# A change to a kernel

A Trainium2 kernel in raw Bass. Each change is traced through the code before it is run; then its result is given, and at the end why.

## The inputs

From the reference program:

~~~python
D_MODEL = 1024
BATCH = 1
SEQ = 1024
DEPTH = 2
DEC_BATCH = 8
DEC_SEQ = 8
PAST_LEN = 1024
PAGE_SIZE = 128
N_SB_LAYERS = (DEPTH + 1) // 2
N_RET_LAYERS = DEPTH // 2
H_A = 8
HD_A = 64
W_A = H_A * HD_A
SB_BIAS_INIT = -6.0
H_B = 4
DK_B = 128
DV_B = 128
F_B = H_B * DK_B
W_B = H_B * DV_B
H_C = 4
DK_C = 256
DV_C = 512
QK_C = H_C * DK_C
W_C = H_C * DV_C
W_EVEN_IN = 4 * W_A + 2 * F_B + 2 * W_B
W_EVEN_MIX = W_A + W_B
W_ODD_IN = 2 * QK_C + 2 * W_C
SPLITS_EVEN = (W_A, 2 * W_A, 3 * W_A, 4 * W_A, 4 * W_A + F_B, 4 * W_A + 2 * F_B, 4 * W_A + 2 * F_B + W_B)
SPLITS_ODD = (QK_C, 2 * QK_C, 2 * QK_C + W_C)
Q_BLOCK = 128
HGRN_CHUNK = 64
RET_CHUNK = 128
ROPE_BASE = 10000.0
NORM_EPS = 1e-6
kernel_name = 'stickbreak_hgrn2_retention_decoder_step'
_drawn_inputs = setup_inputs
def setup_inputs(seed: int = 0) -> dict:
    key = jax.random.key(seed)
    ks = jax.random.split(key, 17)
    f32 = jnp.float32
    n_pages = PAST_LEN // PAGE_SIZE
    n_used = DEC_BATCH * n_pages
    n_pool = (5 * n_used + 3) // 4
    nrm = jax.random.normal
    x_prompt = nrm(ks[0], (BATCH, SEQ, D_MODEL), f32)
    x_sample = nrm(ks[1], (DEC_BATCH, DEC_SEQ, D_MODEL), f32)
    cache_k = nrm(ks[2], (N_SB_LAYERS, n_pool, PAGE_SIZE, H_A, HD_A), f32)
    cache_v = nrm(ks[3], (N_SB_LAYERS, n_pool, PAGE_SIZE, H_A, HD_A), f32)
    page_table = jax.random.permutation(ks[4], n_pool)[:n_used].reshape(DEC_BATCH, n_pages).astype(jnp.int32)
    state_hgrn = 0.5 * nrm(ks[5], (N_SB_LAYERS, DEC_BATCH, H_B, DK_B, DV_B), f32)
    state_ret = 0.5 * nrm(ks[6], (N_RET_LAYERS, DEC_BATCH, H_C, DK_C, DV_C), f32)
    norm_g = 1.0 + 0.1 * nrm(ks[7], (DEPTH, D_MODEL), f32)
    w_in_even = nrm(ks[8], (N_SB_LAYERS, D_MODEL, W_EVEN_IN), f32) * D_MODEL ** -0.5
    w_out_even = nrm(ks[9], (N_SB_LAYERS, W_EVEN_MIX, D_MODEL), f32) * W_EVEN_MIX ** -0.5
    q_norm_g = 1.0 + 0.1 * nrm(ks[10], (N_SB_LAYERS, HD_A), f32)
    k_norm_g = 1.0 + 0.1 * nrm(ks[11], (N_SB_LAYERS, HD_A), f32)
    sb_logit_bias = SB_BIAS_INIT + 0.1 * nrm(ks[16], (N_SB_LAYERS, H_A), f32)
    hgrn_lower_bounds = 0.5 * nrm(ks[12], (N_SB_LAYERS + 1, F_B), f32)
    hgrn_out_norm_g = 1.0 + 0.1 * nrm(ks[13], (N_SB_LAYERS, DV_B), f32)
    w_in_odd = nrm(ks[14], (N_RET_LAYERS, D_MODEL, W_ODD_IN), f32) * D_MODEL ** -0.5
    w_out_odd = nrm(ks[15], (N_RET_LAYERS, W_C, D_MODEL), f32) * W_C ** -0.5
    return {'x_prompt': x_prompt, 'x_sample': x_sample, 'cache_k': cache_k, 'cache_v': cache_v,
            'page_table': page_table, 'state_hgrn': state_hgrn, 'state_ret': state_ret,
            'norm_g': norm_g, 'w_in_even': w_in_even, 'w_out_even': w_out_even,
            'q_norm_g': q_norm_g, 'k_norm_g': k_norm_g, 'sb_logit_bias': sb_logit_bias,
            'hgrn_lower_bounds': hgrn_lower_bounds,
            'hgrn_out_norm_g': hgrn_out_norm_g, 'w_in_odd': w_in_odd, 'w_out_odd': w_out_odd}
def setup_inputs(seed=0):
    import zlib
    import numpy as np
    out = dict(_drawn_inputs(seed))
    spreads = {}
    factors = {'q_norm_g': 64.0, 'sb_logit_bias': 64.0, 'cache_k': 8.0, 'cache_v': 8.0}
    for name, (base, spread) in spreads.items():
        noise = np.random.default_rng([zlib.crc32(name.encode()), seed]).standard_normal(out[name].shape)
        drawn = base * np.exp(spread * noise) if base else spread * noise
        out[name] = __import__('jax').numpy.asarray(drawn.astype(out[name].dtype))
    for name, factor in factors.items():
        out[name] = (out[name] * factor).astype(out[name].dtype)
    return out
~~~

## The kernel

This version passes the check below. Parts that the changes do not touch are left out, as marked.

~~~python
from contextlib import ExitStack, contextmanager
from dataclasses import dataclass
import numpy as np
import concourse.bass as bass
from concourse import mybir
F32 = mybir.dt.float32
F32R = mybir.dt.float32r
I32 = mybir.dt.int32
ACT = mybir.ActivationFunctionType
ALU = mybir.AluOpType
AX_X = mybir.AxisListType.X
P = 128
D = 1024
KD = D // P
TP = 1024
NS, LS = 8, 8
TS = NS * LS
T = TP + TS
NT = TP // P + 1
HA, DA = 8, 64
WA = HA * DA
HB, DB = 4, 128
WB = HB * DB
HC, DK, DV = 4, 256, 512
# ... lines 25 to 44 left out
def by_head(x):
    full = x.rearrange("f t -> (f t)")
    nr = x.shape[0] // (HC * P)
    prompt = full[0:x.shape[0] * TP].rearrange("(h p c r t) -> h p c r t", p=P, h=HC, r=nr, t=P)
# ... lines 49 to 60 left out
NX = 4
LEFT_FM = 16 * (3 * 4 + 8) // 2 + 16
_held = {}
@dataclass
class OutFirst:
    mix_fm: object
    weight: object
# ... lines 68 to 77 stand in the diff
        self.qk_in, self.v_in = [sem(f"qk_in{i}") for i in range(self.NQ)], [sem(f"v_in{i}") for i in range(self.NV)]
        self.smp_qk, self.smp_v, self.raw_in = sem("smp_qk"), sem("smp_v"), [sem(f"raw_in{r}") for r in range(DV // P)]
# ... lines 80 to 86 stand in the diff
    def in_retention(self):
        qk, v = DK // P * P, DV
        steps = lambda x: x.rearrange("p (n j t) -> p n j t", n=self.NQ, t=P)
        q, k = steps(self.at(0, 3 * qk)), steps(self.at(3 * qk, 3 * qk))
        v = self.at(6 * qk, 3 * DV).rearrange("p (n v) -> p n v", n=self.NV)
# ... lines 92 to 98 stand in the diff
        return q, k, v, decay, q_dec, ident, scm, v_s, s1, qd, qd_s
    def load(self, sp):
        q_fm, k_fm, v_tm, tables, weight = self.of
        q, k, v, decay, q_dec, ident, _, v_s, s1, _, _ = self.in_retention()
# ... lines 103 to 105 left out
        for n in range(3):
            for dst, src in ((q, q_fm), (k, k_fm)):
                sp.dma_start(dst[:, n], by_head(src)[0][0, :, n]).then_inc(self.qk_in[n], 16)
            sp.dma_start(v[:, n], v_tm[n * P:n * P + P, 0:DV]).then_inc(self.v_in[n], 16)
            if n == 0:
                for dst, src in zip(self.samples(s1), (q_fm, k_fm)):
                    sp.dma_start(dst, by_head(src)[1].rearrange("h p j t -> p h j t")).then_inc(self.smp_qk, 16)
                sp.dma_start(v_s, v_tm[TP:T].rearrange("t (h n) -> t h n", n=DV)).then_inc(self.smp_v, 16)
        sp.dma_start(flat(q_dec), tables[:, 5 * P:9 * P]).then_inc(self.q_dec_in, 16)
        for r in range(2):
            sp.dma_start(self.raw[:, r, :], weight[r * P:r * P + P, :]).then_inc(self.raw_in[r], 16)
    def samples(self, s1):
        return (s1[:, j, :].rearrange("p (h j t) -> p h j t", h=HC, t=TS) for j in range(2))
def project_in(nc, tag, *args):
    _held[tag] = args
def project_in_now(nc, tag, ahead, x_of, gain_dram, weight, segments, consts, qk_gain_dram=None):
    with nc.cleanup_on_exit(), ExitStack() as ctx:
# ... lines 123 to 129 stand in the diff
        h_lo = sb("h_lo", [P, KD, T], F32R)
        nx = NX if even else 2
        x_in = ahead.x_in if even else ahead.in_projection()[3]
# ... lines 133 to 136 left out
        gain = sb("gain", [P, KD])
# ... lines 138 to 144 left out
        if even:
            stage_fm, negative = ahead.stage_fm, _held["negative"]
# ... lines 147 to 154 left out
        else:
# ... lines 156 to 158 left out
            flat = lambda x: x.rearrange("p s c n -> p (s c n)").rearrange("p (c n) -> p c n", n=D)
            stage_tm = shared[:, 0:ntm].rearrange("p (s n) -> p s n", s=NSTAGE)
            rot = shared[:, ntm:ntm + nrot].rearrange("p (s n) -> p s n", s=4)
            mix = shared[:, 0:2 * KD * P].rearrange("p (s c n) -> p s c n", s=2, c=KD)
# ... lines 163 to 177 stand in the diff
        turned, hi_done, lo_done = sem("turned"), sem("hi"), sem("lo")
        raw_in = [sem("raw0"), sem("raw1")]
# ... lines 180 to 184 left out
        left_tm = [sem(f"left_tm{i}") for i in range(NSTAGE)] if even else ahead.left_tm
        left_fm = ahead.left_fm if even else [sem("left_fm0"), sem("left_fm1")]
# ... lines 187 to 190 left out
        NCONST = 16 * (4 if even else 2)
# ... lines 192 to 206 left out
        def split_by(c):
            return (odd_split if c % 2 else even_split), c // 2 + 1
        def o_bank(t, n):
            return bank[2 * (t % 3) + n]
# ... lines 211 to 219 left out
        def _(sp):
            def load_consts():
                sp.dma_start(ident[:], consts["ident"]).then_inc(const_in, 16)
                sp.dma_start(gain[:], gain_dram, allow_slow_non_contiguous=True).then_inc(const_in, 16)
            def load_raw(b, half):
                sp.dma_start(raw[:, half, :, :], w_rows[:, 4 * half:4 * half + 4, b * WBLK:(b + 1) * WBLK]).then_inc(raw_in[half], 16)
            if even:
                load_consts()
                for i in range(2):
                    sp.dma_start(qk_gain[:, i, :], qk_gain_dram[i].to_broadcast([P, DA])).then_inc(const_in, 16)
# ... lines 230 to 236 left out
                        sp.wait_ge(w_split, t - 2)
                        load_raw(1, t - 3)
# ... lines 239 to 257 stand in the diff
                sp.dma_start(sin, consts["sin"]).then_inc(table_in, 16)
                for half in range(2):
# ... lines 260 to 282 left out
        def _(pool):
            def split_slot(turn_of_slots, slot):
                for half in range(2):
# ... lines 286 to 292 left out
                    nc.gpsimd.tensor_tensor(lo, r, hi.bitcast(F32), ALU.subtract).then_inc(w_split, 1)
            def load_residual(t):
                if t >= 2:
                    pool.wait_ge(y_left[t % 2], 16 * (t // 2))
                    pool.wait_ge(turned, 2 * (t - 2) + 2)
                pool.dma_start(x_in[0:rows_of(t), t % 2, :], out.x_of(t)).then_inc(res_in[t % 2], 16)
# ... lines 299 to 306 stand in the diff
                    nc.gpsimd.tensor_copy(hi, r).then_inc(odd_hi, 1)
                    pool.wait_ge(odd_hi, c // 2 + 1)
                    nc.gpsimd.tensor_tensor(ow_lo[:, c, :], r, hi.bitcast(F32), ALU.subtract).then_inc(odd_split, 1)
                for t in range(2, NT):
                    load_residual(t)
                for slot in range(NSLOT):
                    if slot < NSLOT - 1:
                        pool.wait_ge(chunk_used, 2 * slot + 2)
                    else:
                        pool.wait_ge(o_full, NT)
# ... lines 317 to 323 left out
        def _(pe):
# ... lines 325 to 348 left out
            def unit(kind, at, it, sub, u):
# ... lines 350 to 355 left out
                if kind in BY_TOKEN:
                    t = tile_of(kind, u)
                    tok = slice(t * P, t * P + P)
# ... lines 359 to 365 left out
                else:
# ... lines 367 to 370 left out
                    cols = slice(f * P, f * P + P)
                    ops = [(w, h) for c in range(KD)
                           for h, w in parts((h_hi[:, c, g0:g0 + gn], h_lo[:, c, g0:g0 + gn]),
                                             (w_hi[:, 2 * pair + s, c, cols], w_lo[:, 2 * pair + s, c, cols]))]
# ... lines 375 to 381 stand in the diff
            early_units = UNITS[first] if first in BY_TOKEN else UNITS[first] // 2
            def chunk(t, c):
                hi, lo = m_hi[:, t % 2, c, :], m_lo[:, t % 2, c, :]
                ops = ((hi, ow_hi), (hi, ow_lo), (lo, ow_hi)) if t < NT - 1 else ((hi, ow_hi), (hi, ow_lo))
                for j, (m, w) in enumerate(ops):
                    for n in range(2):
                        mm = pe.matmul(o_bank(t, n)[:], m, w[:, c, n * 512:n * 512 + 512],
# ... lines 389 to 404 stand in the diff
                for t in range(2, NT - 2):
                    first_chunk(t)
                    for c in range(KD):
# ... lines 408 to 410 left out
                    mm.then_inc(o_full, 1)
                    if t == 2:
                        transpose_tile(1)
                for t in range(NT - 2, NT):
                    first_chunk(t)
                    for c in range(KD):
                        mm = chunk(t, c)
                        if t == NT - 1:
                            mm.then_inc(o_full if c == KD - 1 else chunk_used, 1)
# ... lines 420 to 458 left out
        def _(act):
# ... lines 460 to 469 left out
            def act_unit(kind, place, at, it, sub, u):
# ... lines 471 to 527 left out
                if kind == "rotary" and j == 5:
# ... lines 529 to 531 left out
                    prompt, sample = by_head(whole)
                    for part in range(2):
                        act.dma_start(prompt[head, :, :, part],
                                      stage_rot[:, s, part, 0:TP].rearrange("p (c t) -> p c t", t=P)).then_inc(left_fm[s], 16)
                    act.dma_start(sample[head], stage_rot[:, s, :, TP:T]).then_inc(left_fm[s], 16)
            def norm(t):
# ... lines 538 to 545 left out
                nc.scalar.activation(std[0:r, t:t + 1], ssum[0:r, t:t + 1], ACT.Sqrt,
                                     bias=eps[0:r, :], scale=1.0 / D).then_inc(std_done, 1)
            def cast(t):
                cast_hi(t, 0)
# ... lines 550 to 559 stand in the diff
            def store(t):
                act.wait_ge(added, t + 1)
                act.dma_start(out.y_of(t), x_in[0:rows_of(t), t % 2, :]).then_inc(y_left[t % 2], 16)
            act.wait_ge(eps_set, 1)
            if even:
                act.wait_ge(const_in, NCONST)
                for t in range(NT):
                    norm(t)
                    if t >= 1:
# ... lines 569 to 578 stand in the diff
                split_hi(3)
                for t in range(2):
# ... lines 581 to 611 left out
        def _(dve):
# ... lines 613 to 629 left out
            def dve_unit(kind, at, it, sub, u, norm_segments):
# ... lines 631 to 665 left out
                elif j % 2 == 1:
# ... lines 667 to 680 left out
                    dve.tensor_tensor(stage_rot[:, s, 0, g0:g0 + gn], rot[:, 0, 0:gn], rot[:, 2, 0:gn], ALU.subtract).then_inc(staged, 1)
                    dve.tensor_tensor(stage_rot[:, s, 1, g0:g0 + gn], rot[:, 3, 0:gn], rot[:, 1, 0:gn], ALU.add).then_inc(staged, 1)
            def scale(t):
# ... lines 684 to 689 left out
                dve.tensor_scalar(diag[0:r, t % 2, :], ident[0:r, :], rstd[0:r, t:t + 1], None, ALU.mult).then_inc(diag_done, 1)
            def split_lo(t):
# ... lines 692 to 701 stand in the diff
                dve.wait_ge(o_full, t + 1)
                dve.wait_ge(res_in[t % 2], 16 * (t // 2) + 16)
# ... lines 704 to 711 left out
            if even:
                dve.wait_ge(const_in, NCONST)
                for t in range(NT):
                    scale(t)
                    if t >= 1:
# ... lines 717 to 726 stand in the diff
                for t in range(2):
                    add(t)
                    scale(t)
                split_lo(3)
# ... lines 731 to 752 left out
class Pages:
    def __init__(self, nc, ctx, cache_k, cache_v, page_table):
        sb = lambda n, s, d=F32: ctx.enter_context(nc.sbuf_tensor(n, s, d))
        self.NU = 2 * NPAGE
        self.table = sb("page_table", [1, NS * NPAGE], I32)
        self.k = [sb(f"k_page{i}", [P, self.NU, WA]) for i in range(2)]
        self.v = [sb(f"v_page{i}", [P, self.NU, WA]) for i in range(2)]
        self.table_in = nc.alloc_semaphore("table_in")
        self.k_in = [[nc.alloc_semaphore(f"k_in{i}{g}") for g in range(NPAGE)] for i in range(2)]
        self.v_in = [nc.alloc_semaphore(f"v_in{i}") for i in range(2)]
        self.page_table = page_table
        self.cache_k, self.cache_v = (c.rearrange("g t h d -> g t (h d)") for c in (cache_k, cache_v))
# ... lines 765 to 775 left out
class FirstHead:
    NM = 7
# ... lines 778 to 784 stand in the diff
        self.v_prompt = self.place[:, 2 * TP:3 * TP].rearrange("p (c n) -> p c n", n=P)
        self.ident, self.tri, self.upper = (self.place[:, 3 * TP + i * P:3 * TP + (i + 1) * P] for i in range(3))
        self.biases = self.place[:, 3 * TP + 3 * P:3 * TP + 3 * P + HA]
        self.qk_samples = self.place[0:TS, 4 * TP:4 * TP + 2 * WA].rearrange("t (i n) -> t i n", i=2)
        self.mix_samples = self.place[:, 5 * T:5 * T + WA // P * TS].rearrange("p (c t) -> p c t", t=TS)
# ... lines 790 to 797 stand in the diff
        self.of = q_fm, sig_fm, neg_fm, bounds, masks
    def load_prompt(self, sp, q_tm, k_tm, v_tm, bias_dram, consts):
        tiles = lambda x: x[0:TP].rearrange("(t p) n -> p t n", p=P)[:, :, 0:P]
        for i, x in enumerate((q_tm, k_tm)):
            sp.dma_start(self.qk_prompt[:, i], tiles(x)).then_inc(self.qk_load, 16)
        for dst, src in ((self.ident, consts["ident"]), (self.tri, consts["tri"]), (self.upper, consts["mask"]),
                         (self.biases, bias_dram.to_broadcast([P, HA]))):
            sp.dma_start(dst, src).then_inc(self.table_in, 16)
# ... lines 806 to 812 stand in the diff
        for g in range(4):
            sp.dma_start(self.mask[32 * g:32 * g + 32, :, :], masks[0:32, 2:8, 0:32]).then_inc(self.mask_in, 16)
# ... lines 815 to 818 left out
        at, n = 0, T
# ... lines 820 to 823 left out
    def products(self, nc, pool, h, q, f, qd, e):
        nc.gpsimd.tensor_tensor(qd, q, f, ALU.mult).then_inc(self.qd_done, 1)
# ... lines 826 to 831 left out
def attend(nc, *args):
    _held["attend"] = args
def attend_now(nc, first, q_tm, k_prompt, v_prompt, k_samples, v_samples, gate_fm, bias_dram, cache_k, cache_v, page_table, mix_fm, consts):
    with nc.cleanup_on_exit(), ExitStack() as ctx:
        pages = Pages(nc, ctx, cache_k, cache_v, page_table)
        attend_prompt(nc, q_tm, k_prompt, v_prompt, k_samples, gate_fm, bias_dram, mix_fm, consts, pages, first)
        attend_samples(nc, q_tm, k_samples, v_samples, gate_fm, bias_dram, mix_fm, consts, pages, first)
def attend_prompt(nc, q_tm, k_tm, v_tm, k_samples, gate_fm, bias_dram, mix_fm, consts, pages, first):
    with nc.cleanup_on_exit(), ExitStack() as ctx:
        sb = lambda n, s, d=F32: ctx.enter_context(nc.sbuf_tensor(f"ap_{n}", s, d))
        sem = lambda n: nc.alloc_semaphore(f"ap_{n}")
        NQ = 512
        NZ, NX, ND, NW = 6, 6, 5, 3
# ... lines 845 to 847 left out
        later, at, spot = pages.v[1][:].rearrange("p u n -> p (u n)"), 0, []
# ... lines 849 to 851 left out
        v_odd, gate, w, sums = spot
        w, sums = (x.rearrange("p (x n) -> p x n", n=NQ) for x in (w, sums))
        ident, tri, mask, biases, qk_in = first.ident, first.tri, first.upper, first.biases, first.qk_prompt
# ... lines 855 to 867 left out
        const_in, gate_load = first.table_in, sem("gate_load")
# ... lines 869 to 875 left out
        mixed, mix_left = sem("mixed"), first.mix_left
# ... lines 877 to 1084 left out
def attend_samples(nc, q_tm, k_tm, v_tm, gate_fm, bias_dram, mix_fm, consts, pages, first):
    with nc.cleanup_on_exit(), ExitStack() as ctx:
        sb = lambda n, s, d=F32: ctx.enter_context(nc.sbuf_tensor(f"as_{n}", s, d))
        sem = lambda n: nc.alloc_semaphore(f"as_{n}")
        ps = lambda n, s: ctx.enter_context(nc.psum_tensor(f"as_{n}", s, F32))
        HP = HA // 2
# ... lines 1091 to 1098 left out
        mask, sel, own = sb("mask", [P, LS]), sb("sel", [P, 2 * LS]), sb("own", [P, WA])
# ... lines 1100 to 1104 left out
        gate, mix = sb("gate", [P, HP, TS]), first.mix_samples
# ... lines 1106 to 1114 left out
        first_in, const_in = sem("first_in"), sem("const_in")
# ... lines 1116 to 1124 left out
        outputs, mined, mix_left = sem("outputs"), sem("mined"), first.mix_left
        block = ctx.enter_context(nc.Block())
        NFIRST, NCONST = 16 * 3, 16 * 5
# ... lines 1128 to 1311 left out
        def _(dve):
# ... lines 1313 to 1363 left out
            for it in range(NTURN):
# ... lines 1365 to 1386 left out
                    pass
                finish(it, 0)
# ... lines 1389 to 1403 stand in the diff
        four = lambda n, s: [sb(f"{n}{h}", s) for h in range(HB)]
        sem = lambda n: nc.alloc_semaphore(f"hg_{n}")
        ps = lambda n, s: ctx.enter_context(nc.psum_tensor(f"hg_{n}", s, F32))
        NM, NCH, NG = first.NM, TP // P, 2
        NLEV, NPICK, NSAMPLE, APART = NM + 1, 6, 4, 4
# ... lines 1409 to 1415 left out
        gain, eps = sb("gain", [P, 1]), sb("eps", [P, 1])
        rest_of = lambda n, x: [x] + [sb(f"{n}{h}", [P, T]) for h in range(1, HB)]
        f, k, q, qd, e = (rest_of(n, x) for n, x in (("f", first.f), ("k", first.k), ("q", first.q), ("qd", first.qd), ("e", first.e)))
        v, gate, s0 = four("v", [P, NT, P]), four("gate", [P, T]), four("s0", [P, NS, P])
# ... lines 1420 to 1422 left out
        state = sb("state", [P, NCH + 1, P])
# ... lines 1424 to 1430 stand in the diff
        v_in, gate_in, s0_in = ([sem(f"{n}{h}") for h in range(HB)] for n in ("v_in", "g_in", "s_in"))
# ... lines 1432 to 1434 left out
        turned, held, updates, updates_s, state_done = sem("turned"), sem("held"), sem("updates"), sem("updates_s"), sem("state")
# ... lines 1436 to 1442 stand in the diff
        nth = {x: i for i, x in enumerate(order)}
        nth_pick = {x: i for i, x in enumerate(x for x in order if x[1] < NPICK)}
        nth_move = {(h, i - 1): n for n, (h, i) in enumerate(x for x in order if x[1] >= 1)}
# ... lines 1446 to 1472 left out
        def _(sp):
            rows = lambda h: slice(h * P, h * P + P)
            for h in range(HB):
                if h:
                    sp.dma_start(f[h][:], sig_fm[rows(h), :]).then_inc(sig_in[h], 16)
                    sp.dma_start(k[h][:], neg_fm[rows(h), :]).then_inc(neg_in[h], 16)
                    sp.dma_start(q[h][:], q_fm[rows(h), :]).then_inc(q_in[h], 16)
                if h == 1:
                    for dst, src in ((ident[:], consts["ident"]), (own[:], consts["own"]), (ones[:], consts["ones"])):
                        sp.dma_start(dst, src).then_inc(const_in, 16)
                    sp.dma_start(gain[:], out_gain.rearrange("(k a) -> k a", a=1), allow_slow_non_contiguous=True).then_inc(const_in, 16)
            for h in range(HB):
                sp.dma_start(v[h][:, 0:NT - 1, :], v_tm[0:TP, rows(h)].rearrange("(c p) n -> p c n", p=P)).then_inc(v_in[h], 16)
                sp.dma_start(v[h][0:TS, NT - 1, :], v_tm[TP:T, rows(h)]).then_inc(v_in[h], 16)
                sp.dma_start(s0[h][:], state_in[:, h].rearrange("b k v -> k b v")).then_inc(s0_in[h], 16)
                sp.dma_start(gate[h][:], gate_fm[rows(h), :]).then_inc(gate_in[h], 16)
            for h in range(HB):
                out = mix_fm[WA + h * P:WA + h * P + P, :]
                sp.wait_ge(state_done, NCH * (h + 1))
                sp.dma_start(state_prompt[h], state[:, NCH, :]).then_inc(state_left, 16)
# ... lines 1493 to 1503 stand in the diff
        def _(pool):
            def level(h, i):
                if i == 0 and h + 1 < HB:
# ... lines 1507 to 1512 left out
            def rest(h):
                pool.wait_ge(v_in[h], 32)
                if h == 0:
                    pool.wait_ge(const_in, NCONST)
# ... lines 1517 to 1529 left out
        def _(act):
# ... lines 1531 to 1545 left out
            def squares(h, g):
                src, _, tok = outputs_of(g)
# ... lines 1548 to 1551 left out
            def scales(h, g):
                _, total, tok = outputs_of(g)
# ... lines 1554 to 1592 left out
        def _(dve):
# ... lines 1594 to 1604 left out
            def pick(h, i):
                n = nth_pick[h, i]
                mask = first.mask[:, NPICK - 1 - i, :]
# ... lines 1608 to 1611 left out
                dve.copy_predicated(picks[h][:, 0:NCH, :], mask.unsqueeze(1).to_broadcast([P, NCH, 32]), near[n % 2][:, 0:NCH, :]).then_inc(picked, 1)
# ... lines 1613 to 1617 left out
            def finish(h, g):
                src, _, tok = outputs_of(g)
                n = tok.stop - tok.start
                dve.wait_ge(rs_done, 3 * h + g + 1)
# ... lines 1622 to 1628 stand in the diff
                for c in range(4 * g, 4 * g + 4):
                    u = o[g][:, c % 4, :]
                    if c == 0:
                        dve.tensor_copy(state[:, 1, :], u).then_inc(state_done, 1)
                    else:
                        dve.wait_ge(state_done, NCH * h + c)
                        dve.scalar_tensor_tensor(state[:, c + 1, :], state[:, c, :], ends[:, c:c + 1], u, ALU.mult, ALU.add).then_inc(state_done, 1)
            def states_s(h, g):
                dve.wait_ge(dec_done, h + 1)
                dve.wait_ge(updates_s, NG * h + g + 1)
# ... lines 1639 to 1667 left out
        def _(pe):
            def level(h, i):
# ... lines 1670 to 1678 left out
                if i < NPICK:
# ... lines 1680 to 1682 left out
                    for c in range(NCH + 1 if i < NSAMPLE else NCH):
                        for g in range(4 if c < NCH else 2):
                            tok = slice(c * P + 32 * g, c * P + 32 * g + 32)
# ... lines 1686 to 1701 left out
            def sums(h, g):
                _, total, tok = outputs_of(g)
                pe.wait_ge(sq_done, 3 * h + g + 1)
                pe.matmul(total, ones[:], sq[g % 2][:, 0:tok.stop - tok.start], start=True, stop=True).then_inc(sum_done, 1)
            def rest(h):
# ... lines 1707 to 1739 left out
                for c in range(NCH):
                    if c % 4 == 0:
                        pe.wait_ge(state_done, NCH * h + c + 4)
                    tok = slice(c * P, c * P + P)
# ... lines 1744 to 1762 left out
                mm.then_inc(o_done, 1)
                yield
                sums(h, NG)
            run(level, rest)
def project_out(nc, tag, mix_fm, weight, x_of, y_of):
    if tag == "out0":
# ... lines 1769 to 1776 stand in the diff
    _held["retention"] = args
def retention_out(nc, ahead, q_fm, k_fm, v_tm, g_tm, state_in, state_prompt, state_samples, mix_fm, consts, weight, x_of, y_of):
    with nc.cleanup_on_exit(), ExitStack() as ctx:
        sb = lambda n, s, d=F32: ctx.enter_context(nc.sbuf_tensor(f"rt_{n}", s, d))
        sem = lambda n: nc.alloc_semaphore(f"rt_{n}")
        ps = lambda n, s: ctx.enter_context(nc.psum_tensor(f"rt_{n}", s, F32))
        NCH, J, R = TP // P, DK // P, DV // P
# ... lines 1784 to 1786 left out
        NQ, NV = ahead.NQ, ahead.NV
# ... lines 1788 to 1797 left out
        q, k, v, decay, q_dec, ident, scm, v_s, s1_odd, qd, qd_s = ahead.in_retention()
# ... lines 1799 to 1812 left out
        m_hi, m_lo = sb("m_hi", [P, 2, R, P], F32R), sb("m_lo", [P, 2, R, P], F32R)
# ... lines 1814 to 1823 left out
        table_in, const_in, smp_qk, smp_v, stacked = ahead.table_in, sem("const_in"), ahead.smp_qk, ahead.smp_v, [sem(f"stacked{s}") for s in range(NS)]
# ... lines 1825 to 1835 left out
        o_done, u_done, us_done = sem("o"), sem("u"), sem("us")
        sq_done, ln_done, rs_done, gated, state_done, s1_done = (sem(n) for n in ("sq", "ln", "rs", "gated", "state", "s1"))
        tr_done, m_rounded, m_split = sem("tr"), sem("m_rounded"), sem("m_split")
# ... lines 1839 to 1841 left out
        state_left, y_left = sem("state_left"), sem("y_left")
# ... lines 1843 to 1964 left out
        def _(pool):
            def split_weights(h):
                for r in range(1, R, 2):
                    pool.wait_ge(w_rounded, R * h + r + 1)
                    nc.gpsimd.tensor_tensor(w_lo[:, r, :], raw_of(h, r), w_hi[:, r, :].bitcast(F32), ALU.subtract).then_inc(w_split_p, 1)
# ... lines 1970 to 2008 left out
        def _(pe):
# ... lines 2010 to 2023 left out
            def turn_out(m):
# ... lines 2025 to 2027 left out
                for r in range(R):
                    part = og[:, m % 2, r * P:r * P + P]
# ... lines 2030 to 2179 left out
            def round_weights(h):
                for r in range(R):
                    if h and r < R - 1:
                        act.wait_ge(w_used, (R - 1) * (h - 1) + r + 1)
                    elif h:
                        act.wait_ge(full, 2 * out_of[h - 1, NCH - 1] + 2)
                    act.wait_ge(raw_in[r], 16 * (h + 1))
                    nc.scalar.copy(w_hi[:, r, :], raw_of(h, r)).then_inc(w_rounded, 1)
# ... lines 2188 to 2251 left out
            def split_weights(h):
                for r in range(0, R, 2):
                    dve.wait_ge(w_rounded, R * h + r + 1)
                    dve.tensor_tensor(w_lo[:, r, :], raw_of(h, r), w_hi[:, r, :].bitcast(F32), ALU.subtract).then_inc(w_split_d, 1)
# ... lines 2256 to 2378 left out
def build(nc, a, o, consts):
    dram = lambda n, s: nc.dram_tensor(n, s, F32).ap()
    q_tm = dram("q_tm", (T, WA))
# ... lines 2382 to 2384 left out
    k_p, v_p, k_s, v_s = (tm2(o[n]) for n in ("k_prompt", "v_prompt", "k_sample", "v_sample"))
# ... lines 2386 to 2406 left out
    project_out(nc, "out0", mix0, a["w_out_even"][0], tile(x_p, x_s), tile(y1, y1[TP:T]))
    q1_fm, k1_fm = dram("q1_fm", (HC * DK, T)), dram("k1_fm", (HC * DK, T))
    v1_tm, g1_tm = dram("v1_tm", (T, WC)), dram("g1_tm", (T, WC))
    def head_fm(x, first=0):
# ... lines 2411 to 2422 left out
    consts = {n[6:]: nc.dram_tensor(n, v.shape, mybir.dt.from_np(v.dtype), kind="ExternalInput").ap()
              for n, v in arrays.items() if n.startswith("table_")}
# ... lines 2425 to 2438 left out
~~~

## The check

Each version is built for the chip and then run in the instruction-level simulator with its race detector on. The run must end, and the outputs must be finite and agree with the reference within bounds. A version can fail by a data race, a semaphore race, a deadlock, NaN or inf, wrong values, a read of memory that it has not written, or a refusal by the build. The simulator fills memory that was never written with NaN and refuses most reads of bytes that still belong to an earlier tile. The race detector takes semaphore waits and drains, with what follows from them, as order. Queue order serves between TensorE's matmuls and transposes, except in the row-tile case below; on another engine it does not order a compute instruction's write after an earlier compute instruction's read, whatever the distance. It also counts as data races, when nothing orders them, two engines on one PSUM bank and 32-partition quadrant, reads included; two matmuls from different row tiles of one tiling mode into one bank and quadrant; and two Pool instructions in which different Q7 cores both read or both write the same 16 partitions, the cores being counted from each operand's start partition. A wait on an engine's compute instruction covers its earlier compute instructions. Most reads of SBUF or PSUM bytes last written under another tensor's name are refused, padding included.

## Change 1, to the kernel above

~~~diff
--- before.py
+++ after.py
@@ -68,10 +68,19 @@
     x_of: object
     y_of: object
 class Ahead:
-    N, NQ, NV = 4 * T + 2 * T + 2 * D, 3, 3
-    def __init__(self, nc, ctx, q_fm, k_fm, v_tm, tables, weight):
+    NA, NB, NQ, NV = 4 * T + 2 * T, 2 * D, 3, 3
+    NRAW = KD // 2
+    def __init__(self, nc, ctx, part, q_fm, k_fm, v_tm, tables, weight, out):
         sem = lambda n: nc.alloc_semaphore(f"ahead_{n}")
-        self.place = ctx.enter_context(nc.sbuf_tensor("ahead_place", [P, self.N], F32))
+        self.part = part, ctx.enter_context(nc.sbuf_tensor("ahead_place", [P, self.NB], F32))
+        self.out = out
+        self.oraw = self.at(0, self.NRAW * D).rearrange("p (c n) -> p c n", n=D)
+        self.mix = self.at(4 * D, 2 * KD * P).rearrange("p (s c n) -> p s c n", s=2, c=KD)
+        self.mix_last, self.mix_samples = self.at(self.NA + D, TP), self.at(self.NA - TS, TS)
+        self.oraw_in, self.mix_in = [sem(f"oraw{i}") for i in range(self.NRAW)], [sem(f"mix{i}") for i in range(2)]
+        self.mix_left = sem("mix_left")
+        self.mix_cols = out.mix_fm.rearrange("(c p) t -> p c t", p=P)
+        self.out_rows = out.weight.rearrange("(c p) n -> p c n", p=P)
         self.k_dec = ctx.enter_context(nc.sbuf_tensor("ahead_k_dec", [P, HC], F32))
         self.raw = ctx.enter_context(nc.sbuf_tensor("ahead_raw", [P, 2, D], F32))
         self.table_in, self.q_dec_in = sem("table_in"), sem("q_dec_in")
@@ -80,7 +89,14 @@
         self.left_tm = [sem(f"left_tm{i}") for i in range(NSTAGE)]
         self.of = q_fm, k_fm, v_tm, tables, weight
     def at(self, first, n):
-        return self.place[:, first:first + n]
+        part, first = (self.part[1], first - self.NA) if first >= self.NA else (self.part[0], first)
+        return part[:, first:first + n]
+    def load_weights(self, sp):
+        for c in range(self.NRAW):
+            sp.dma_start(self.oraw[:, c, :], self.out_rows[:, c, :]).then_inc(self.oraw_in[c], 16)
+    def load_mixes(self, sp):
+        for t in range(2):
+            sp.dma_start(self.mix[:, t, 0:KD - 1, :], self.mix_cols[:, 0:KD - 1, t * P:t * P + P]).then_inc(self.mix_in[t], 16)
     def in_projection(self):
         stage_rot = self.at(0, 4 * T).rearrange("p (s a t) -> p s a t", s=2, a=2)
         return stage_rot, self.at(4 * T, T), self.at(5 * T, T), self.at(6 * T, 2 * D).rearrange("p (s n) -> p s n", s=2)
@@ -92,7 +108,7 @@
         per_head = lambda x: x.rearrange("p (h t) -> p h t", h=HC)
         decay, q_dec = per_head(self.at(3072, 512)), per_head(self.at(3584, 512))
         ident, scm = self.at(6400, P), self.at(4096, 2 * P).rearrange("p (i n) -> p i n", i=2)
-        v_s = self.place[0:TS, 4352:6400].rearrange("t (h v) -> t h v", h=HC)
+        v_s = self.at(4352, 2048)[0:TS].rearrange("t (h v) -> t h v", h=HC)
         s1 = self.at(7552, 2 * DV).rearrange("p (j v) -> p j v", v=DV)
         qd = self.at(6528, 512).rearrange("p (i j t) -> p i j t", i=2, t=P)
         qd_s = self.at(7040, 512).rearrange("p (h j t) -> p h j t", h=HC, t=TS)
@@ -123,7 +139,7 @@
         sb = lambda n, s, d=F32: ctx.enter_context(nc.sbuf_tensor(f"{tag}_{n}", s, d))
         sem = lambda n: nc.alloc_semaphore(f"{tag}_{n}")
         even = tag == "even"
-        out = None if even else OutFirst(*_held.pop("out0"))
+        out = None if even else ahead.out
         bank = [ctx.enter_context(nc.psum_tensor(f"{tag}_bank{i}", [P, 512], F32)) for i in range(NBANK)]
         turn = [ctx.enter_context(nc.psum_tensor(f"{tag}_turn{i}", [P, 4, P], F32)) for i in range(2)]
         h_hi = sb("h_hi", [P, KD, T + TS], F32R)
@@ -163,15 +179,16 @@
             m_hi, m_lo = sb("m_hi", [P, 2, KD, P], F32R), sb("m_lo", [P, 2, KD, P], F32R)
             square, lower = stage_rot[:, 0, 0, 0:D], x_in[0:TS, 0, 0:2 * WBLK]
             ow_hi, ow_lo = flat(w_hi[:]), flat(w_lo[:])
-            oraw = ahead.at(0, KD // 2 * D).rearrange("p (c n) -> p c n", n=D)
-            NRAW = KD // 2
-            oraw_in = [sem(f"oraw{i}") for i in range(NRAW)]
+            oraw, oraw_in, NRAW = ahead.oraw, ahead.oraw_in, ahead.NRAW
             mix_in, res_in, y_left = ([sem(f"{n}{i}") for i in range(2)] for n in ("mix", "res", "y_left"))
             even_hi, even_split, odd_hi, odd_split = sem("even_hi"), sem("even_split"), sem("odd_hi"), sem("odd_split")
+            zero_hi = sem("zero_hi")
             m_hi_done, m_split = sem("m_hi"), sem("m_split")
+            first_hi, first_split, parts_of_mix = sem("first_hi"), sem("first_split"), (slice(0, 4), slice(4, KD - 1), slice(KD - 1, KD))
             o_full, added, summed, chunk_used, table_in = sem("o_full"), sem("added"), sem("summed"), sem("chunk_used"), sem("table_in")
-            mix_cols = out.mix_fm.rearrange("(c p) t -> p c t", p=P)
-            ow_rows = out.weight.rearrange("(c p) n -> p c n", p=P)
+            mix_cols, ow_rows = ahead.mix_cols, ahead.out_rows
+            def first_mixes(cs):
+                return ahead.mix_last.rearrange("p (t n) -> p t n", n=P)[:, 0:2].unsqueeze(2) if cs.stop == KD else ahead.mix[:, :, cs, :]
         const_in = sem("const_in")
         x_load = [sem(f"x_load{i}") for i in range(nx)]
         sumsq_done, std_done, rstd_done, diag_done = sem("sumsq"), sem("std"), sem("rstd"), sem("diag")
@@ -239,19 +256,20 @@
             else:
                 def load_mix(t):
                     r = rows_of(t)
-                    if t >= 2:
-                        sp.wait_ge(m_split, t - 1)
+                    if t >= 4:
+                        sp.wait_ge(m_split, t - 3)
                     sp.dma_start(mix[:, t % 2, :, 0:r], mix_cols[:, :, t * P:t * P + r]).then_inc(mix_in[t % 2], 16)
-                for c in range(KD):
-                    if c >= NRAW:
-                        sp.wait_ge(*split_by(c - NRAW))
+                load_consts()
+                for c in range(NRAW, KD):
+                    sp.wait_ge(*split_by(c - NRAW))
                     sp.dma_start(oraw[:, c % NRAW, :], ow_rows[:, c, :]).then_inc(oraw_in[c % NRAW], 16)
-                    if c < 2:
-                        load_mix(c)
-                    if c == 2:
-                        load_consts()
+                    if c == NRAW + 1:
+                        sp.wait_ge(ahead.mix_left, 32 * HB)
+                        for t in range(2, 4):
+                            load_mix(t)
                 for t in range(2, NT):
-                    load_mix(t)
+                    if t >= 4:
+                        load_mix(t)
                     if t in (3, 4):
                         load_raw(0, t - 3)
                 sp.dma_start(cos, consts["cos"]).then_inc(table_in, 16)
@@ -299,8 +317,12 @@
             pool.sem_inc(w_used, 2)
             if not even:
                 for c in range(1, KD, 2):
-                    if c < 4:
-                        load_residual(c // 2)
+                    if c == 1:
+                        load_residual(0)
+                    if c == 5:
+                        pool.wait_ge(ahead.mix_left, 32 * HB)
+                        pool.wait_ge(first_split, 3)
+                        load_residual(1)
                     r, hi = oraw[:, c % NRAW, :], ow_hi[:, c, :]
                     pool.wait_ge(oraw_in[c % NRAW], 16 * (c // NRAW) + 16)
                     pool.sem_inc(w_at_hand, 1)
@@ -375,7 +397,6 @@
                 product(out, ops, u == 0)
             for by in (True, False):
                 pe.sem_inc(free[by], NBANK)
-            pe.wait_ge(const_in, NCONST)
             first, first_n, _, first_at = next(starts())
             assert first_n == 1
             early = 0
@@ -389,16 +410,26 @@
                                        start=(c == 0 and j == 0), stop=(c == KD - 1 and j == len(ops) - 1))
                 return mm
             def first_chunk(t):
-                pe.wait_ge(m_split, t + 1)
+                pe.wait_ge(m_split, t - 1)
                 if t >= 3:
                     pe.wait_ge(added, t - 2)
+            def begin_tiles():
+                for hi_part, w, done, first_of in ((m_hi, ow_hi, (zero_hi, 1), True), (m_lo, ow_hi, (first_split, 1), False),
+                                                   (m_hi, ow_lo, (even_split, 1), False)):
+                    if first_of:
+                        pe.wait_ge(first_hi, 1)
+                    pe.wait_ge(*done)
+                    for t in range(2):
+                        for n in range(2):
+                            pe.matmul(o_bank(t, n)[:], hi_part[:, t, 0, :], w[:, 0, n * 512:n * 512 + 512], start=first_of, stop=False)
             def project_tiles():
-                for c in range(KD):
+                begin_tiles()
+                for c in range(1, KD):
+                    pe.wait_ge(*split_by(c))
+                    for i, cs in enumerate(parts_of_mix):
+                        if c == cs.start:
+                            pe.wait_ge(first_split, i + 1)
                     for t in range(2):
-                        if c == 0:
-                            first_chunk(t)
-                        if t == 0:
-                            pe.wait_ge(*split_by(c))
                         mm = chunk(t, c)
                         if c == KD - 1:
                             mm.then_inc(o_full, 1)
@@ -550,10 +581,14 @@
                 cast_hi(t, 1)
             def split_hi(t):
                 r = rows_of(t)
-                act.wait_ge(mix_in[t % 2], 16 * (t // 2) + 16)
-                if t >= 2:
-                    act.wait_ge(o_full, t - 1)
+                act.wait_ge(mix_in[t % 2], 16 * (t // 2))
+                act.wait_ge(o_full, t - 1)
                 nc.scalar.copy(m_hi[:, t % 2, :, 0:r], mix[:, t % 2, :, 0:r]).then_inc(m_hi_done, 1)
+            def split_first_hi(i):
+                if i == 0:
+                    for x in ahead.mix_in:
+                        act.wait_ge(x, 16)
+                nc.scalar.copy(m_hi[:, :, parts_of_mix[i], :], first_mixes(parts_of_mix[i])).then_inc(first_hi, 1)
             def round_weights(c):
                 act.wait_ge(oraw_in[c % NRAW], 16 * (c // NRAW) + 16)
                 nc.scalar.copy(ow_hi[:, c, :], oraw[:, c % NRAW, :]).then_inc(even_hi, 1)
@@ -569,10 +604,11 @@
                         cast(t - 1)
                 cast(NT - 1)
             else:
-                split_hi(0)
-                round_weights(0)
-                split_hi(1)
-                for c in range(2, KD, 2):
+                split_first_hi(0)
+                round_weights(2)
+                split_first_hi(1)
+                split_first_hi(2)
+                for c in range(4, KD, 2):
                     round_weights(c)
                 act.wait_ge(const_in, NCONST)
                 split_hi(2)
@@ -692,10 +728,14 @@
                 r = rows_of(t)
                 hi = m_hi[:, t % 2, :, 0:r]
                 lo = m_lo[:, t % 2, :, :] if r == P else m_hi[:, t % 2, :, r:2 * r]
-                dve.wait_ge(m_hi_done, t + 1)
+                dve.wait_ge(m_hi_done, t - 1)
                 dve.tensor_tensor(lo, mix[:, t % 2, :, 0:r], hi.bitcast(F32), ALU.subtract).then_inc(m_split, 1)
+            def split_first_lo(i):
+                cs = parts_of_mix[i]
+                dve.wait_ge(first_hi, i + 1)
+                dve.tensor_tensor(m_lo[:, :, cs, :], first_mixes(cs), m_hi[:, :, cs, :].bitcast(F32), ALU.subtract).then_inc(first_split, 1)
             def split_weights(c):
-                dve.wait_ge(even_hi, c // 2 + 1)
+                dve.wait_ge(*((even_hi, c // 2) if c else (zero_hi, 1)))
                 dve.tensor_tensor(ow_lo[:, c, :], oraw[:, c % NRAW, :], ow_hi[:, c, :].bitcast(F32), ALU.subtract).then_inc(even_split, 1)
             def add(t):
                 r = rows_of(t)
@@ -717,10 +757,14 @@
                         gain_and_split(t - 1)
                 gain_and_split(NT - 1)
             else:
-                split_lo(0)
+                dve.wait_ge(oraw_in[0], 16)
+                dve.tensor_copy(ow_hi[:, 0, :], oraw[:, 0, :]).then_inc(zero_hi, 1)
+                split_first_lo(0)
                 split_weights(0)
-                split_lo(1)
-                for c in range(2, KD, 2):
+                split_weights(2)
+                split_first_lo(1)
+                split_first_lo(2)
+                for c in range(4, KD, 2):
                     split_weights(c)
                 dve.wait_ge(const_in, NCONST)
                 split_lo(2)
@@ -778,7 +822,7 @@
     def __init__(self, nc, ctx, q_fm, sig_fm, neg_fm, bounds, masks):
         sb = lambda n, s, d=F32: ctx.enter_context(nc.sbuf_tensor(f"first_{n}", s, d))
         sem = lambda n: nc.alloc_semaphore(f"first_{n}")
-        self.place = sb("place", [P, NX * D + 2 * T])
+        self.place = sb("place", [P, Ahead.NA])
         self.x_in = self.place[:, 0:NX * D].rearrange("p (s n) -> p s n", s=NX)
         self.stage_fm = self.place[:, NX * D:NX * D + 2 * T].rearrange("p (s t) -> p s t", s=2)
         self.qk_prompt = self.place[:, 0:2 * TP].rearrange("p (a c n) -> p a c n", a=2, c=TP // P)
@@ -790,8 +834,10 @@
         self.left_fm, self.v_load = ([sem(f"{n}{i}") for i in range(2)] for n in ("left_fm", "v_load"))
         self.table_in, self.qk_load, self.samples_in, self.mix_left = (sem(n) for n in ("table_in", "qk_load", "samples_in", "mix_left"))
         self.f, self.k, self.q, self.qd, self.e = (self.place[:, i * T:(i + 1) * T] for i in range(5))
-        self.mask = sb("mask", [P, 6, 32], I32)
-        self.ab, self.diff, self.half = sb("ab", [P, 2, HB]), sb("diff", [P, 2, HB]), sb("half", [P, 2, HB])
+        at = NX * D + 2 * D
+        self.mask = self.place[:, at:at + 6 * 32].bitcast(I32).rearrange("p (l n) -> p l n", l=6)
+        self.ab, self.diff, self.half = (self.place[:, at + 6 * 32 + i * 2 * HB:at + 6 * 32 + (i + 1) * 2 * HB].rearrange("p (e h) -> p e h", e=2)
+                                         for i in range(3))
         self.lb, self.om = self.half[:, 0, :], self.half[:, 1, :]
         self.ab_in, self.f_in, self.k_in, self.q_in, self.mask_in = (sem(n) for n in ("ab_in", "f_in", "k_in", "q_in", "mask_in"))
         self.prep, self.f_done, self.k_done, self.qd_done, self.e_done = sem("prep"), sem("f"), sem("k"), sem("qd"), sem("e")
@@ -806,7 +852,7 @@
         sp.dma_start(self.v_prompt, tiles(v_tm)).then_inc(self.v_load[0], 16)
     def load(self, sp):
         q_fm, sig_fm, neg_fm, bounds, masks = self.of
-        sp.dma_start(self.ab[:], bounds.rearrange("e (h k) -> k e h", k=P), allow_slow_non_contiguous=True).then_inc(self.ab_in, 16)
+        sp.dma_start(self.ab, bounds.rearrange("e (h k) -> k e h", k=P), allow_slow_non_contiguous=True).then_inc(self.ab_in, 16)
         sp.dma_start(self.f, sig_fm[0:P, :]).then_inc(self.f_in, 16)
         sp.dma_start(self.k, neg_fm[0:P, :]).then_inc(self.k_in, 16)
         sp.dma_start(self.q, q_fm[0:P, :]).then_inc(self.q_in, 16)
@@ -1389,15 +1435,8 @@
                 copy_weights(it, 1)
                 finish(it, 1)
 def hgrn(nc, q_fm, sig_fm, v_tm, gate_fm, bounds, out_gain, state_in, state_prompt, state_samples, mix_fm, consts):
-    neg_fm = _held["negative"] = nc.dram_tensor("sig_neg_fm", (WB, T), F32).ap()
-    q_tm, k_tm, v_attend, _, _, _, bias_dram, *_ = _held["attend"]
-    _held["prompt"] = q_tm, k_tm, v_attend, bias_dram
-    with nc.cleanup_on_exit(), ExitStack() as ctx:
-        first = FirstHead(nc, ctx, q_fm, sig_fm, neg_fm, bounds, consts["level_mask"])
-        project_in_now(nc, "even", first, *_held.pop("even"))
-        attend_now(nc, first, *_held.pop("attend"))
-        hgrn_now(nc, first, q_fm, sig_fm, neg_fm, v_tm, gate_fm, out_gain, state_in, state_prompt, state_samples, mix_fm, consts)
-def hgrn_now(nc, first, q_fm, sig_fm, neg_fm, v_tm, gate_fm, out_gain, state_in, state_prompt, state_samples, mix_fm, consts):
+    _held["hgrn"] = q_fm, sig_fm, v_tm, gate_fm, bounds, out_gain, state_in, state_prompt, state_samples, mix_fm, consts
+def hgrn_now(nc, first, ahead, q_fm, sig_fm, neg_fm, v_tm, gate_fm, out_gain, state_in, state_prompt, state_samples, mix_fm, consts):
     with nc.cleanup_on_exit(), ExitStack() as ctx:
         sb = lambda n, s, d=F32: ctx.enter_context(nc.sbuf_tensor(f"hg_{n}", s, d))
         two = lambda n, s: [sb(f"{n}{i}", s) for i in range(2)]
@@ -1424,7 +1463,7 @@
         vx = sb("vx", [TS, NS, P])
         s1, s_dec = sb("s1", [P, NS, P]), sb("s_dec", [P, NS, P])
         sq, rs = two("sq", [P, 4 * P]), two("rs", [P, 4 * P])
-        on, mix = sb("on", [P, 4 * P]), sb("mix", [P, T])
+        on, mix, mix_s = sb("on", [P, 4 * P]), ahead.mix_last, ahead.mix_samples
         const_in, eps_set, cleared, zeroed = sem("const_in"), sem("eps_set"), sem("cleared"), sem("zeroed")
         sig_in, neg_in = ([None] + [sem(f"{n}{h}") for h in range(1, HB)] for n in ("sig_in", "neg_in"))
         q_in = [first.q_in] + [sem(f"q_in{h}") for h in range(1, HB)]
@@ -1436,7 +1475,7 @@
         vx_done, dec_done, s1_done, s_left = sem("vx"), sem("dec"), sem("s1"), sem("s_left")
         o_done, sq_done, sum_done, ln_done, rs_done, on_done, mixed = (
             sem("o"), sem("sq"), sem("sum"), sem("ln"), sem("rs"), sem("on"), sem("mixed"))
-        mix_left, state_left = sem("mix_left"), sem("state_left")
+        mix_left, state_left = ahead.mix_left, sem("state_left")
         block = ctx.enter_context(nc.Block())
         NCONST = 16 * 4
         order = [(h, s - APART * h) for s in range(APART * (HB - 1) + NLEV) for h in range(HB) if 0 <= s - APART * h < NLEV]
@@ -1493,11 +1532,17 @@
                 sp.wait_ge(s1_done, NG * (h + 1))
                 sp.dma_start(state_samples[:, h].rearrange("b k v -> k b v"), s1[:]).then_inc(s_left, 16)
                 sp.wait_ge(mixed, 3 * h + 2)
-                sp.dma_start(out[:, 0:TP], mix[:, 0:TP]).then_inc(mix_left, 16)
+                sp.dma_start(out[:, 0:TP], mix).then_inc(mix_left, 16)
                 sp.wait_ge(mixed, 3 * h + 3)
-                sp.dma_start(out[:, TP:T], mix[:, TP:T]).then_inc(mix_left, 16)
-            sp.wait_ge(mix_left, 32 * HB)
-            sp.wait_ge(first.mix_left, 16 * (HA // 2 + 1))
+                sp.dma_start(out[:, TP:T], mix_s).then_inc(mix_left, 16)
+                if h == 1:
+                    sp.wait_ge(o_done, 3)
+                    sp.wait_ge(dec_done, 1)
+                    ahead.load_weights(sp)
+                if h == HB - 2:
+                    sp.wait_ge(mix_left, 32 * (HB - 1))
+                    sp.wait_ge(first.mix_left, 16 * (HA // 2 + 1))
+                    ahead.load_mixes(sp)
             sp.wait_ge(state_left, 16 * HB)
             sp.wait_ge(s_left, 16 * HB)
         @block.gpsimd
@@ -1622,7 +1667,7 @@
                 dve.wait_ge(mixed, 3 * h + g)
                 dve.tensor_tensor(on[:, 0:n], src, rs[g % 2][:, 0:n], ALU.mult).then_inc(on_done, 1)
                 dve.wait_ge(on_done, 3 * h + g + 1)
-                dve.scalar_tensor_tensor(mix[:, tok], on[:, 0:n], gain[:, 0:1], gate[h][:, tok], ALU.mult, ALU.mult).then_inc(mixed, 1)
+                dve.scalar_tensor_tensor(mix[:, tok] if g < NG else mix_s, on[:, 0:n], gain[:, 0:1], gate[h][:, tok], ALU.mult, ALU.mult).then_inc(mixed, 1)
             def states(h, g):
                 ends = first.blocks(f[h], e[h], NM)
                 dve.wait_ge(updates, NG * h + g + 1)
@@ -1769,8 +1814,16 @@
         _held["out0"] = (mix_fm, weight, x_of, y_of)
         return
     q_fm, k_fm, v_tm, *_, consts = args = _held.pop("retention")
+    q_hg, sig_fm, v_hg, gate_hg, bounds, *rest_hg = _held.pop("hgrn")
+    neg_fm = _held["negative"] = nc.dram_tensor("sig_neg_fm", (WB, T), F32).ap()
+    q_tm, k_tm, v_attend, _, _, _, bias_dram, *_ = _held["attend"]
+    _held["prompt"] = q_tm, k_tm, v_attend, bias_dram
     with nc.cleanup_on_exit(), ExitStack() as ctx:
-        ahead = Ahead(nc, ctx, q_fm, k_fm, v_tm, consts["ret_p"], weight)
+        first = FirstHead(nc, ctx, q_hg, sig_fm, neg_fm, bounds, consts["level_mask"])
+        project_in_now(nc, "even", first, *_held.pop("even"))
+        attend_now(nc, first, *_held.pop("attend"))
+        ahead = Ahead(nc, ctx, first.place, q_fm, k_fm, v_tm, consts["ret_p"], weight, OutFirst(*_held.pop("out0")))
+        hgrn_now(nc, first, ahead, q_hg, sig_fm, neg_fm, v_hg, gate_hg, *rest_hg)
         project_in_now(nc, "odd", ahead, *_held.pop("odd"))
         retention_out(nc, ahead, *args, weight, x_of, y_of)
 def retention(nc, *args):
~~~

### Trace

1. Inventory, in diff order.
 - `Ahead`: the area becomes part 0 (`first.place`, `NA`) and part 1 (`ahead_place`, `NB`). New views are `oraw`, `mix`, `mix_last`, `mix_samples`; new semaphores are `oraw_in`, `mix_in`, `mix_left`. `load_weights` and `load_mixes` are new, and `v_s` goes through `at`.
 - Odd projection: it takes `out`, `oraw` and `oraw_in` from `ahead`, and adds `zero_hi`, `first_hi`, `first_split`, `parts_of_mix`.
 - SP: constants come first, weight chunks 4..7 follow, and tiles 2, 3 load after `mix_left`.
 - Pool: residual 1 moves to c == 5.
 - PE: the `const_in` wait goes, and `begin_tiles` issues chunk 0.
 - ACT/DVE: tiles 0, 1 are split in three parts, and DVE rounds weight chunk 0.
 - `FirstHead`: `place` grows; mask, ab, diff and half move into it.
 - hgrn: it is postponed to `project_out`; its mix lives in `ahead`; prefetches are issued at h == 1 and h == 2.

2. Layout. T = 1088, so NA = 6528 and NB = 2048. Their sum 8576 equals the old `4*T + 2*T + 2*D`. The `at` calls must not straddle 6528: `at(4352, 2048)` ends at 6400, `at(6400, P)` ends at 6528, `at(5*T, T)` ends at 6528. `at(6528, 512)`, `at(7040, 512)` and `at(7552, 1024)` become part 1 columns 0, 512 and 1024..2048. All fit.

3. Part 0 in hgrn. f, k, q, qd, e of head 0 cover 0..5440. `first.mix_samples` is 5440..5696, mask 6144..6336, ab/diff/half 6336..6360, and `ahead.mix_samples` 6464..6528. `oraw` is 0..4096 and `ahead.mix` is 4096..6144. The mask and lb/om, which head 3 may still need, are untouched by either prefetch.

4. Does the mask clash with `stage_fm`? `stage_fm` is 4096..6272, so mask bytes 6144..6272 lie on slot 1's tail. The even projection's stores read that slot. `first.load` writes f at column 0 over `qk_prompt`, so it belongs after the prompt attention. The tail of e and `mix_samples` already lie in slot 1 (5184..6272) and need those same stores finished. The exact `left_fm` wait is left out, so the printed lines show no new hazard, though the ordering line is unseen.

5. Is `load_weights` early at h == 1? It overwrites f, k, q and most of qd of head 0. SP has by then passed `state_done` >= 16, `s1_done` >= 4 and `mixed` >= 6, then `o_done` >= 3 and `dec_done` >= 1. All three outputs of head 0 have been normalised and its states computed, so every consumer of these arrays has finished through the chain. Heads 1..3 have separate tensors by `rest_of`.

6. `load_mixes` at h == 2 covers chunks 0..6. Chunks 4, 5, 6 are hgrn heads 0, 1, 2; `mix_left` >= 96 is exactly their six stores, head 3's not being issued yet. Chunks 0..3 need `first.mix_left` >= 80, which is waited. That wait also frees `first.mix_samples`; e[0] is dead by step 5. Chunk 7 never comes from DRAM for tiles 0, 1: it is read from `mix_last`, head 3's final product, shape [P,2,1,P], matching `m_hi[:, :, 7:8, :]`.

7. The end wait on `mix_left` was removed. The stores of head 3 may be in flight when the block ends, but their sources (`mix_last`, `mix_samples`) and their semaphore belong to the outer scope. Readers of chunk 7 in DRAM begin with `load_mix(2)`, after SP's `mix_left` >= 128. The later `sin` load over 6464..6528 follows the same wait. Residual 1 overwrites part 1 columns 1024..2048, which is `mix_last`; Pool waits `mix_left` 128 and `first_split` 3, and DVE reached 3 only after `first_hi` 3. Both the DMA's and the engines' reads are covered. Residual 0 uses columns 0..1024, unused before.

8. Weights. DVE waits `oraw_in[0]` 16, rounds chunk 0 and raises `zero_hi`. `round_weights(2)`, (4), (6) give `even_hi` 1, 2, 3; `split_weights` waits c//2 = 1, 2, 3. `even_split` runs 1..4 for chunks 0, 2, 4, 6, as `split_by` expects. SP reloads slot 0 after `even_split` 1 (both reads of it on DVE), slot 1 after `odd_split` 1, slot 2 after `even_split` 2, slot 3 after `odd_split` 2. `oraw_in` goes 16, then 32, with no ambiguous wait.

9. Deadlock by hand. ACT runs hi part 0, weight 2, hi 1, hi 2, weight 4. Weight 4 needs SP's reload, which needs DVE's `split_weights(0)`, which needs only `first_hi` 1 and `zero_hi`. Pool at c == 5 needs `first_split` 3, which DVE reaches before weight 4. SP's c == 5 load is issued before its `mix_left` wait, which outstanding stores satisfy. No cycle appears.

10. PE. `begin_tiles` waits `first_hi` 1 and `zero_hi` 1, issues four `start=True` products to banks 0..3, then lo·hi after `first_split` 1 and hi·lo after `even_split` 1. Each bank gets one start, and chunks c >= 1 never start. At c = 4 the wait is `first_split` 2 and at c = 7 it is 3, covering parts 4..6 and 7. `stop` and `o_full` remain at c = 7. The three products of chunk 0 are complete.

11. Tiles from 2. `split_hi(2)` waits `mix_in[0]` 16 and `o_full` 1; t = 3 waits 16 and 2; t = 8 waits 64 (loads 2, 4, 6, 8) and 7. DVE waits `m_hi_done` t-1 and PE waits `m_split` t-1, so t = 2 gives 1 and t = 8 gives 7. `load_mix(4)` waits `m_split` 1, tile 2's reads; `load_mix(8)` waits 5, tile 6's. The cos/sin loads over `ahead.mix` come after `m_split` 5, later on DVE than all of `first_split`, which itself followed ACT's reads.

12. Is the removed PE `const_in` wait needed? DVE waits `const_in` before `scale`, which produces `diag`. The PE transpose lines are left out; a wait on `diag_done` there would carry the order. `load_raw(0, 0)` at t = 3 loses an earlier `m_split` wait; `raw`'s definition is left out, and nothing printed aliases it.

13. Operands. The new DVE copy is SBUF to SBUF with F32R output, the conversion already done on ACT and Pool. The four-dimensional mix slices merge (c, n) for the first two parts and have c of size one for the last. The int32 mask is a same-size bitcast. Argument unpacking of `hgrn` matches `hgrn_now`, and `attend`, `even` and `out0` are held before use.

14. Space. Odd and retention keep 8576 words. The even part grows by 6528 - 6272 - 216 = 40 words. hgrn gains about 2048 + 4 + 2048 + 40 - 1088 = 3052 words, some 12 KB. Printed hgrn tensors plus `place` and `ahead` make about 46,800 of 53,248 words; several tensors are left out, so no total can be formed.

15. Forecast: no printed line yields a fault. The riskiest access is residual 1 over `mix_last`, closed by `pool.wait_ge(first_split, 3)` with `pool.wait_ge(ahead.mix_left, 32 * HB)`. Remaining risks are hgrn space and the unseen waits of steps 4 and 12. A pass is expected.

Verdict before the run: it passes the check (chance of passing: 77 in 100).

### Result

The version passed the check. It also gave the right result on a Trainium2 chip.

## Why change 1 passed

A near version failed with a semaphore race:

~~~text
SemaphoreRace: DVE (I-15988) waits for semaphore $148 odd_even_hi >= 1, which can be met by DVE (I-15984) (incremented it to 1) and also by Activation (I-15156) (incremented it to 2): on hardware the wait may pass after either.
~~~

From that version to this one:

~~~diff
--- before.py
+++ after.py
@@ -183,4 +183,5 @@
             mix_in, res_in, y_left = ([sem(f"{n}{i}") for i in range(2)] for n in ("mix", "res", "y_left"))
             even_hi, even_split, odd_hi, odd_split = sem("even_hi"), sem("even_split"), sem("odd_hi"), sem("odd_split")
+            zero_hi = sem("zero_hi")
             m_hi_done, m_split = sem("m_hi"), sem("m_split")
             first_hi, first_split, parts_of_mix = sem("first_hi"), sem("first_split"), (slice(0, 4), slice(4, KD - 1), slice(KD - 1, KD))
@@ -414,5 +415,5 @@
                     pe.wait_ge(added, t - 2)
             def begin_tiles():
-                for hi_part, w, done, first_of in ((m_hi, ow_hi, (even_hi, 1), True), (m_lo, ow_hi, (first_split, 1), False),
+                for hi_part, w, done, first_of in ((m_hi, ow_hi, (zero_hi, 1), True), (m_lo, ow_hi, (first_split, 1), False),
                                                    (m_hi, ow_lo, (even_split, 1), False)):
                     if first_of:
@@ -735,5 +736,5 @@
                 dve.tensor_tensor(m_lo[:, :, cs, :], first_mixes(cs), m_hi[:, :, cs, :].bitcast(F32), ALU.subtract).then_inc(first_split, 1)
             def split_weights(c):
-                dve.wait_ge(even_hi, c // 2 + 1)
+                dve.wait_ge(*((even_hi, c // 2) if c else (zero_hi, 1)))
                 dve.tensor_tensor(ow_lo[:, c, :], oraw[:, c % NRAW, :], ow_hi[:, c, :].bitcast(F32), ALU.subtract).then_inc(even_split, 1)
             def add(t):
@@ -758,5 +759,5 @@
             else:
                 dve.wait_ge(oraw_in[0], 16)
-                dve.tensor_copy(ow_hi[:, 0, :], oraw[:, 0, :]).then_inc(even_hi, 1)
+                dve.tensor_copy(ow_hi[:, 0, :], oraw[:, 0, :]).then_inc(zero_hi, 1)
                 split_first_lo(0)
                 split_weights(0)
~~~

The fragile place is the rounding of even weight chunks, now divided between two engines. DVE rounds chunk 0 with `dve.tensor_copy(ow_hi[:, 0, :], oraw[:, 0, :]).then_inc(zero_hi, 1)`. ACT rounds chunks 2, 4 and 6 in `round_weights` and raises `even_hi` to 1, 2 and 3. Nothing orders ACT's chunk 2 after DVE's chunk 0 or after the waits for chunk 0, so the two need separate semaphores. `dve.wait_ge(*((even_hi, c // 2) if c else (zero_hi, 1)))` provides them: chunk 0 waits for `zero_hi` 1, and chunks 2, 4 and 6 wait for `even_hi` 1, 2 and 3. PE's first products in `begin_tiles` wait on `(zero_hi, 1)` too.

The near version put both producers on `even_hi`. The message names the wait `odd_even_hi >= 1` of DVE (I-15988), which DVE (I-15984) or Activation (I-15156) could meet. I-15984 is likely the chunk 0 copy and I-15156 likely chunk 2's rounding. ACT's increment alone could release DVE's subtraction, or PE's wait on `(even_hi, 1)`, before `ow_hi[:, 0, :]` is complete. The deciding rule, that one wait must not be open to different unordered increments, comes from the message. That the loose wait does harm on the chip is not run; the Trainium skill's page on VectorE does say that queue order does not make a same-engine read-after-write safe.

The trace in hindsight. The forecast was right. Step 8 decided it: it gave `zero_hi` to chunk 0 and counted `even_hi` 1, 2, 3 for ACT's chunks alone. Its closing words "with no ambiguous wait" speak of `oraw_in` only. It did not say what a shared counter would break, and step 15 ranked residual 1 as riskiest instead. Steps 5 to 7 closed the prefetch into reused space with 16, 4 and 6, then 96 and 80, then 128; these recount correctly. Step 4 (the `left_fm` wait), step 12 (the transpose waits and `raw`) and step 14 (tensors left out of the sum) rested on left-out lines. The pass settles the build's space and, for the checker, the orderings of steps 4 and 12; the chip run gave the right result.

To carry over. When one item of a counted series moves to another engine, check whether its increment still shares the series' semaphore. If an increment that a wait does not count is ordered neither after that wait nor after the increments it counts, give the moved item its own semaphore and recount every wait, the PE's included.
